# A change to a kernel

A Trainium2 kernel in Tile. Each change is traced through the code before it is run; then its result is given, and at the end why.

## The inputs

From the reference program:

~~~python
D_MODEL = 1024
BATCH = 1
SEQ = 512
DEPTH = 2
GRID_W = 64
Q_BLOCK = 128
ROPE_THETA = 10000.0
EPS = 1e-6
GQA_HEADS = 8
GQA_KV_HEADS = 2
GQA_GROUP = GQA_HEADS // GQA_KV_HEADS
GQA_HEAD_DIM = 64
GQA_WIDTH = GQA_HEADS * GQA_HEAD_DIM
GQA_KV_WIDTH = GQA_KV_HEADS * GQA_HEAD_DIM
MLA_HEADS = 8
MLA_Q_RANK = 256
MLA_KV_RANK = 128
MLA_NOPE_DIM = 64
MLA_ROPE_DIM = 32
MLA_V_DIM = 64
MLA_QK_DIM = MLA_NOPE_DIM + MLA_ROPE_DIM
MLA_WIDTH = MLA_HEADS * MLA_V_DIM
MIX_WIDTH = GQA_WIDTH + MLA_WIDTH
IN_SIZES = (GQA_WIDTH, GQA_KV_WIDTH, GQA_KV_WIDTH, MLA_Q_RANK, MLA_KV_RANK + MLA_ROPE_DIM)
IN_WIDTH = sum(IN_SIZES)
IN_OFFSETS = tuple(int(v) for v in np.cumsum(IN_SIZES)[:-1])
MEM_TOKENS = 256
MEM_HEADS = 4
MEM_HEAD_DIM = 128
MEM_WIDTH = MEM_HEADS * MEM_HEAD_DIM
N_EXPERTS = 16
EXPERT_FF = 512
EC_CAPACITY_FACTOR = 2
kernel_name = "hybrid_gqa_mla_memxattn_ecmoe_encoder"
_drawn_inputs = setup_inputs
def setup_inputs(seed: int = 0) -> dict:
    key = jax.random.key(seed)
    ks = iter(jax.random.split(key, 32))
    L = DEPTH
    def w(shape, fan_in):
        return jax.random.normal(next(ks), shape, jnp.float32) * fan_in ** -0.5
    def gain(shape):
        return 1.0 + 0.02 * jax.random.normal(next(ks), shape, jnp.float32)
    return {
        "x": jax.random.normal(next(ks), (BATCH, SEQ, D_MODEL), jnp.float32),
        "mem": jax.random.normal(next(ks), (BATCH, MEM_TOKENS, D_MODEL), jnp.float32),
        "ln_mix": gain((L, D_MODEL)),
        "w_in": w((L, D_MODEL, IN_WIDTH), D_MODEL),
        "gqa_q_norm": gain((L, GQA_HEAD_DIM)),
        "gqa_k_norm": gain((L, GQA_HEAD_DIM)),
        "mla_q_norm": gain((L, MLA_Q_RANK)),
        "mla_kv_norm": gain((L, MLA_KV_RANK)),
        "w_q_b": w((L, MLA_Q_RANK, MLA_HEADS * MLA_QK_DIM), MLA_Q_RANK),
        "w_kv_b": w((L, MLA_KV_RANK, MLA_HEADS * (MLA_NOPE_DIM + MLA_V_DIM)), MLA_KV_RANK),
        "out_norm_gqa": gain((L, GQA_WIDTH)),
        "out_norm_mla": gain((L, MLA_WIDTH)),
        "w_o": w((L, MIX_WIDTH, D_MODEL), MIX_WIDTH),
        "ln_mem": gain((L, D_MODEL)),
        "ln_mem_kv": gain((L, D_MODEL)),
        "w_mem_q": w((L, D_MODEL, MEM_WIDTH), D_MODEL),
        "w_mem_kv": w((L, D_MODEL, 2 * MEM_WIDTH), D_MODEL),
        "w_mem_o": w((L, MEM_WIDTH, D_MODEL), MEM_WIDTH),
        "ln_ffn": gain((L, D_MODEL)),
        "w_router": w((L, D_MODEL, N_EXPERTS), D_MODEL),
        "w_gate": w((L, N_EXPERTS, D_MODEL, EXPERT_FF), D_MODEL),
        "w_up": w((L, N_EXPERTS, D_MODEL, EXPERT_FF), D_MODEL),
        "w_down": w((L, N_EXPERTS, EXPERT_FF, D_MODEL), EXPERT_FF),
        "ln_final": gain((D_MODEL,)),
    }
def setup_inputs(seed=0):
    import zlib
    import numpy as np
    out = dict(_drawn_inputs(seed))
    spreads = {}
    factors = {'gqa_q_norm': 4.102,
     'gqa_k_norm': 3.811,
     'mla_q_norm': 3.646,
     'out_norm_gqa': 3.047,
     'out_norm_mla': 3.247,
     'ln_mem': 8.0,
     'ln_mem_kv': 8.0,
     'ln_ffn': 3.802,
     'ln_final': 2.922}
    for name, (base, spread) in spreads.items():
        noise = np.random.default_rng([zlib.crc32(name.encode()), seed]).standard_normal(out[name].shape)
        drawn = base * np.exp(spread * noise) if base else spread * noise
        out[name] = __import__('jax').numpy.asarray(drawn.astype(out[name].dtype))
    for name, factor in factors.items():
        out[name] = (out[name] * factor).astype(out[name].dtype)
    return out
~~~

## The kernel

This version passes the check below. Parts that the changes do not touch are left out, as marked.

~~~python
from contextlib import ExitStack
import numpy as np
import concourse.bass as bass
import concourse.tile as tile
from concourse import mybir
from concourse._compat import with_exitstack
F32 = mybir.dt.float32
F32R = mybir.dt.float32r
AF = mybir.ActivationFunctionType
ALU = mybir.AluOpType
AX = mybir.AxisListType
PSUM = bass.MemoryType.PSUM
P = 128
D = 1024
S = 512
L = 2
NB = S // P
ND = D // P
EPS = 1e-6
NE = 16
CAP = 64
FF = 512
EW_KEEP = 2
EW_A = 21
EW_B = (1, 8, 9, 0, 2, 3, 4, 5, 6, 10, 11, 12, 7)
NK0 = 1
V0 = 3
AFTER = 11
WARM_FROM = (8, 0)
WARM = 2
WARM_F = 15
XA = (2, 4)
MT = 6
MEM_EARLY = [0, 0, 2, 2]
OUT_EARLY = 3
KEEP_A = 2
KEEP_B = 1
RT = 3
MN = 7
MS = 10
FL_A = 1
P_BUFS = 5
B4 = 11
LA = 4
FO_SPLIT = 4
W_PRIO = 20
PT_M, PT_U, PT_N = 4, (1,), 64
POOL_M, POOL_U, POOL_N = 2, (1,), 64
EVAC_A = [(0, 1), (0, 3), (1, 1), (1, 3)]
EVAC = [(0, 1), (0, 3), (1, 1), (1, 3)]
EARLY = [(2, 2), (3, 0), (3, 2)]
@with_exitstack
def kernel_body(ctx: ExitStack, tc: tile.TileContext, a: dict, out: bass.AP):
    nc = tc.nc
    const = ctx.enter_context(tc.tile_pool(name="const", bufs=1))
    ew = ctx.enter_context(tc.tile_pool(name="ew", bufs=EW_KEEP))
    kt = ctx.enter_context(tc.tile_pool(name="kt", bufs=2))
    ps = ctx.enter_context(tc.tile_pool(name="ps", bufs=8, space=PSUM))
    hbm = ctx.enter_context(tc.tile_pool(name="hbm", bufs=1, space=bass.MemoryType.DRAM))
    uid = [0]
    def nm(s):
        uid[0] += 1
        return f"{s}_{uid[0]}"
    def bank():
        return ps.tile([P, 512], F32, tag="ps", name=nm("ps"))
    x = const.tile([P, NB, D], F32, name="x")
    ident = const.tile([P, P], F32, name="ident")
    nc.scalar.dma_start(ident, a["ident"])
    gains = const.tile([P, L, 43], F32, name="gains")
    nc.scalar.dma_start(gains, a["gains"])
    xd = a["x"].rearrange("(b p) d -> p b d", p=P)
    def load_x(i):
        nc.sync.dma_start(x[:, :, i * 256:i * 256 + 256], xd[:, :, i * 256:i * 256 + 256])
    mhalf = const.tile([P, 16], F32, name="mhalf")
    nc.gpsimd.memset(mhalf, -0.5)
    ones = const.tile([P, 1], F32, name="ones")
    nc.gpsimd.memset(ones, 1.0)
    iota = const.tile([P, S], F32, name="iota")
    fold = const.tile([P, NE], F32, name="fold")
    def late_constants():
        nc.sync.dma_start(iota, a["iota"])
        nc.sync.dma_start(fold, a["fold"])
    G_MIX, G_MEM, G_MKV, G_FFN, G_CQ, G_CKV, G_OG, G_OM = 0, 8, 16, 24, 32, 34, 35, 39
    def gain(l, base, i):
        return gains[:, l, base + i:base + i + 1]
    def rstd(pool, ss, n, width, tag="rs", eps=EPS):
        v = pool.tile([P, n], F32, tag=tag + "v", name=nm("var"), bufs=2)
        nc.vector.tensor_scalar(v, ss, 1.0 / width, eps, op0=ALU.mult, op1=ALU.add)
        r = pool.tile([P, n], F32, tag=tag, name=nm("rstd"), bufs=2)
        nc.gpsimd.tensor_tensor(out=r, in0=v, in1=mhalf[:, :n], op=ALU.pow)
        return r
    def split(dst_hi, dst_lo, src, scale=1.0):
        if isinstance(scale, float) and scale == 1.0:
            i = nc.scalar.copy(dst_hi, src)
            nc.vector.tensor_tensor(out=dst_lo, in0=src, in1=dst_hi.bitcast(F32), op=ALU.subtract)
        else:
            i = nc.scalar.activation(dst_hi, src, AF.Copy, scale=scale)
            nc.vector.scalar_tensor_tensor(out=dst_lo, in0=src, scalar=scale, in1=dst_hi.bitcast(F32),
                                           op0=ALU.mult, op1=ALU.subtract)
        return i
    class Weights:
        def __init__(self, pool, chunks):
            self.pool, self.chunks, self.made, self.dma, self.i = pool, chunks, [], [], 0
        def make(self, ahead):
            while len(self.made) < min(self.i + ahead, len(self.chunks)):
                src, nk, n = self.chunks[len(self.made)]
                raw = self.pool.tile([P, 2, 512], F32, tag="raw", name=nm("raw"), bufs=3)
                hi = self.pool.tile([P, 2, 512], F32R, tag="whi", name=nm("whi"), bufs=2)
                lo = self.pool.tile([P, 2, 512], F32R, tag="wlo", name=nm("wlo"), bufs=2)
                self.dma.append(nc.sync.dma_start(raw[:, :nk, :n], src))
                with tc.high_priority(offset=W_PRIO):
                    split(hi[:, :nk, :n], lo[:, :nk, :n], raw[:, :nk, :n])
                self.made.append((hi, lo))
        def get(self):
            self.make(2)
            self.i += 1
            return self.made[self.i - 1]
    def mm3(o, lh, ll, rh, rl, start, stop):
        nc.tensor.matmul(o, lh, rh, start=start, stop=False)
        nc.tensor.matmul(o, ll, rh, start=False, stop=False)
        nc.tensor.matmul(o, lh, rl, start=False, stop=stop)
    def square_sum(pool, junk, ss, src, n, scale=1.0):
        j = pool.tile([P, 512], mybir.dt.bfloat16, tag="junk", name=nm("junk"), bufs=1) if junk is None else junk
        nc.scalar.activation(j[:, :n], src, AF.Square, scale=scale, accum_out=ss)
    class Norm:
        def __init__(self, src):
            self.src = src
            self.ss = const.tile([P, NB, 2], F32, tag="nss", name=nm("nss"), bufs=3)
            self.v = const.tile([P, NB], F32, tag="nv", name=nm("nv"), bufs=3)
            self.r = const.tile([P, NB], F32, tag="nr", name=nm("nr"), bufs=3)
        def half(self, b, n, pool, junk=None):
            square_sum(pool, junk, self.ss[:, b, n:n + 1], self.src(b)[:, n * 512:(n + 1) * 512], 512)
        def rstd(self, b):
            ss, v = self.ss[:, b, :], self.v[:, b:b + 1]
            nc.vector.tensor_scalar(v, ss[:, 0:1], 1.0 / D, EPS, op0=ALU.mult, op1=ALU.add)
            nc.vector.scalar_tensor_tensor(out=v, in0=ss[:, 1:2], scalar=1.0 / D, in1=v, op0=ALU.mult, op1=ALU.add)
            self.last = nc.gpsimd.tensor_tensor(out=self.r[:, b:b + 1], in0=v, in1=mhalf[:, :1], op=ALU.pow)
            return self.r[:, b:b + 1]
        def apply(self, b, dst):
            nc.vector.tensor_scalar(dst, self.src(b), self.rstd(b), None, op0=ALU.mult)
    def x_norm():
        return Norm(lambda b: x[:, b, :])
    def softmax_exp(pool, s, n, groups=1, scale=None):
        m = pool.tile([P, groups], F32, tag="smm", name=nm("smm"), bufs=6)
        nc.vector.tensor_reduce(out=m, in_=s.rearrange("p (g n) -> p g n", g=groups), axis=AX.X, op=ALU.max, negate=True)
        if scale is not None:
            nc.vector.tensor_scalar(m, m, scale, None, op0=ALU.mult)
        p = pool.tile([P, 512], F32, tag="P", name=nm("P"), bufs=P_BUFS)
        z = pool.tile([P, groups], F32, tag="smz", name=nm("smz"), bufs=6)
        for g in range(groups):
            nc.scalar.activation(p[:, g * n:(g + 1) * n], s[:, g * n:(g + 1) * n], AF.Exp,
                                 bias=m[:, g:g + 1], scale=1.0 if scale is None else scale,
                                 accum_out=z[:, g:g + 1])
        return p, z
    def softmax_div(pool, p, z, n, groups=1, pool_engine=False):
        rz = pool.tile([P, groups], F32, tag="smr", name=nm("smr"), bufs=6)
        nc.vector.reciprocal(out=rz, in_=z)
        if pool_engine:
            nc.gpsimd.tensor_tensor(out=p, in0=p, in1=rz.broadcast_to([P, n]), op=ALU.mult)
            return
        for g in range(groups):
            pg = p[:, g * n:(g + 1) * n]
            nc.vector.tensor_scalar(pg, pg, rz[:, g:g + 1], None, op0=ALU.mult)
    ahead = {}
    ks2 = [[2 * i, 2 * i + 1] for i in range(4)]
    for l in range(L):
        core_s, mix_s = ExitStack(), ExitStack()
        cp = core_s.enter_context(tc.tile_pool(name=f"core{l}", bufs=1, reuse_waits="tile"))
        ap = mix_s.enter_context(tc.tile_pool(name=f"mix{l}", bufs=1, reuse_waits="tile"))
        def b4(shape, dt, n):
            return cp.tile(shape, dt, tag="b4", name=nm(n), bufs=B4)
# ... lines 172 to 180 left out
        W = Weights(cp, chunks)
        def gemm_tok(his, los, ks, n, post=()):
            acc = [bank() for _ in range(NB)]
            nk = sum(len(k) for k in ks)
            for ci, kk in enumerate(ks):
                wh, wl = W.get()
                for b in range(NB):
                    bs = slice(b * P, (b + 1) * P)
                    for j, k in enumerate(kk):
                        mm3(acc[b][:, :n], his[k][:, bs], los[k][:, bs], wh[:, j, :n], wl[:, j, :n], k == 0, k == nk - 1)
                    if (ci, b) in post:
                        post[ci, b]()
            return acc
        def transposed(xn, nblk, base, kper, also=None, lazy=False):
            his, los = [], []
            def more():
                th = b4([P, kper, nblk * P], F32R, "hTh")
                tl = b4([P, kper, nblk * P], F32R, "hTl")
                for i in range(kper):
                    d = len(his)
                    pt = bank()
                    for b in range(nblk):
                        nc.tensor.transpose(pt[:, b * P:(b + 1) * P], xn(b)[:, d * P:(d + 1) * P], ident)
                    split(th[:, i, :], tl[:, i, :], pt[:, :nblk * P], gain(l, base, d))
                    if also is not None:
                        also(d, pt[:, :nblk * P])
                    his.append(th[:, i, :])
# ... lines 208 to 213 left out
        def x_transposed(base, lazy=False):
            return transposed(lambda b: x[:, b, :], NB, base, 2, lazy=lazy)
# ... lines 216 to 225 left out
        mix_norm, ev = x_norm(), ap.tile([P, NB], F32, tag="ev", name=nm("ev"))
        def mix_rstd():
            for b in range(NB):
                for n in range(2):
                    mix_norm.half(b, n, cp)
                mix_norm.rstd(b)
            nc.vector.tensor_scalar(ev, mix_norm.v, EPS, None, op0=ALU.mult)
        tabs = {}
        qkg = ap.tile([P, 128], F32, tag="qkg", name=nm("qkg"))
        rope_m = ap.tile([P, 2, NB, 32], F32, tag="rope_m", name=nm("rope_m"))
        def rope_tables():
# ... lines 237 to 240 left out
            rope_g = ap.tile([P, 2, NB, 64], F32, tag="rope", name=nm("rope_g"))
            nc.sync.dma_start(rope_g, a["rope_g"])
            for nme, goff, sc in (("q", 0, 0.125), ("k", 64, 1.0)):
                g1 = ap.tile([P, 64], F32, tag="g1" + nme, name=nm("g1"))
                nc.gpsimd.tensor_scalar(g1, qkg[:, goff:goff + 64], sc, None, op0=ALU.mult)
                tcos = ap.tile([P, NB, 64], F32, tag="tc" + nme, name=nm("tc"))
                tsin = ap.tile([P, NB, 64], F32, tag="ts" + nme, name=nm("ts"))
# ... lines 248 to 255 left out
        qk = ap.tile([P, NB, 768], F32, tag="u12", name=nm("qk"))
        vg = ap.tile([P, NB, 128], F32, tag="vg", name=nm("vg"))
        cq = ap.tile([P, NB, 416], F32, tag="cq", name=nm("cq"))
        def rope_heads(pt, b, dst, nh, tab):
            w = nh * 64
            pt = pt[:, :w]
            j = ap.tile([P, 384], F32, tag="rsq", name=nm("rsq"))
            nc.scalar.square(j[:, :w], pt)
            ss = ap.tile([P, 8], F32, tag="rss", name=nm("rss"), bufs=2)
# ... lines 265 to 269 left out
            t1 = ap.tile([P, 384], F32, tag="rt1", name=nm("rt1"), bufs=RT)
            t1v = t1[:, :w].rearrange("p (h d) -> p h d", d=64)
            nc.vector.tensor_tensor(out=t1v, in0=pv, in1=tcos[:, b:b + 1, :].broadcast_to([P, nh, 64]), op=ALU.mult)
            t2 = ap.tile([P, 384], F32, tag="rt2", name=nm("rt2"), bufs=2)
# ... lines 274 to 280 left out
            def scale():
                for d in dst:
                    nc.vector.tensor_tensor(out=d, in0=t1v, in1=r.unsqueeze(2).broadcast_to([P, nh, 64]), op=ALU.mult)
            late.append(scale)
        late = []
        def flush(keep):
            while len(late) > keep:
                late.pop(0)()
        def q_cols(b, h0, nh):
            return [qk[:, b, h0 * 64:(h0 + nh) * 64].rearrange("p (h d) -> p h d", d=64)]
# ... lines 291 to 293 left out
        def evac_a(b):
            kc = qk[:, b, 512:768].rearrange("p (h r d) -> p h r d", h=2, r=2)
            rope_heads(acc_a[b][:, 0:128], b, [kc[:, :, r, :] for r in range(2)], 2, tabs["k"])
            rope_heads(acc_a[b][:, 256:384], b, q_cols(b, 0, 2), 2, tabs["q"])
            flush(KEEP_A)
            nc.scalar.activation(vg[:, b, :], acc_a[b][:, 128:256], AF.Copy, scale=mix_norm.r[:, b:b + 1])
# ... lines 300 to 304 left out
        def evac_b(b):
            rope_heads(acc_b[b], b, q_cols(b, 2, 6), 6, tabs["q"])
            flush(KEEP_B if b < NB - 1 else 0)
        class Unit:
            pass
        def stage_a(u):
            u.p, u.z = softmax_exp(cp, u.pair.score(u.r, u.qb), S)
        def stage_a2(u):
            softmax_div(cp, u.p, u.z, S, pool_engine=u.i % POOL_M in POOL_U and u.i < POOL_N)
        def stage_b(u):
            if u.w % 4 == 0:
                u.pair.pt = [b4([P, NB, 256], F32, "PT") for _ in range(2)]
            u.pt = u.pair.pt
            pt = bank()
            for tb in range(NB):
                nc.tensor.transpose(pt[:, tb * P:(tb + 1) * P], u.p[:, tb * P:(tb + 1) * P], ident)
            qs = slice(u.qb % 2 * P, u.qb % 2 * P + P)
            copy = nc.vector.tensor_copy if u.i % PT_M in PT_U and u.i < PT_N else nc.scalar.copy
            copy(u.pt[u.r][:, :, qs], pt.rearrange("p (t q) -> p t q", t=NB))
        def stage_c(u):
# ... lines 325 to 330 left out
            for tb in range(NB):
                for r in range(2):
                    nc.tensor.matmul(o[r * 64:r * 64 + 64, qs], u.pair.v(r, tb), u.pt[r][:, tb, :],
                                     start=tb == 0, stop=tb == NB - 1)
            if u.w == 7:
                u.pair.grp.add(o)
        class Group:
            def __init__(self, gbase, norm=None):
                self.gbase, self.norm, self.h, self.l, self.sq = gbase, norm, [], [], None
            def add(self, o):
                t = b4([P, 2, S], F32R, "oT")
                split(t[:, 0, :], t[:, 1, :], o, gain(l, self.gbase, len(self.h)))
                self.h.append(t[:, 0, :])
                self.l.append(t[:, 1, :])
                s2 = ap.tile([P, S], F32, tag="osq", name=nm("osq"), bufs=2)
                nc.scalar.square(s2, o)
                if self.sq is None:
                    self.sq = s2
                else:
                    nc.gpsimd.tensor_tensor(out=self.sq, in0=self.sq, in1=s2, op=ALU.add)
            def block(self, n, b):
# ... lines 352 to 355 left out
                for k in range(4):
                    wh, wl = self.w[k // 2]
                    mm3(acc, self.h[k][:, bs], self.l[k][:, bs], wh[:, k % 2, :], wl[:, k % 2, :], k == 0, k == 3)
                if n == 0 and b == 0:
                    pss = bank()
                    for i in range(NB):
                        nc.tensor.matmul(pss[:, i:i + 1], self.sq[:, i * P:(i + 1) * P], ones[:, 0:1], start=True,
                                         stop=True)
                    self.r = rstd(cp, pss[:, 0:NB], NB, 512, tag="ro")
                xs = x[:, b, n * 512:(n + 1) * 512]
                nc.vector.scalar_tensor_tensor(out=xs, in0=acc, scalar=self.r[:, b:b + 1], in1=xs,
                                               op0=ALU.mult, op1=ALU.add)
                if self.norm is not None:
                    self.norm.half(b, n, cp)
            def pieces(self):
                return [lambda n=n, b=b: self.block(n, b) for n in range(2) for b in range(NB)]
# ... lines 372 to 378 left out
        def prep_kk():
            kk = ap.tile([P, 2, 2, S], F32R, tag="k8", name=nm("kk"), bufs=2)
            st["kk"] = kk
            for h in range(2):
                pk = bank()
                for b in range(NB):
                    nc.tensor.transpose(pk[:, b * P:(b + 1) * P], qk[:, b, 512 + h * P:512 + h * P + P], ident)
                split(kk[:, h, 0, :], kk[:, h, 1, :], pk)
        def prep_q(hp):
            pq = bank()
            for b in range(NB):
                nc.tensor.transpose(pq[:, b * P:(b + 1) * P], qk[:, b, hp * P:(hp + 1) * P], ident)
            t = ap.tile([P, 2, S], F32R, tag="qm4", name=nm("qs"), bufs=4)
            for r in range(2):
                split(t[r * 64:r * 64 + 64, r, :], t[64 - r * 64:128 - r * 64, r, :], pq[r * 64:r * 64 + 64, :])
            st["q", hp] = t
        def pair_g(hp):
            pr = Pair()
            t, kk, kvh = st["q", hp], st["kk"], hp // 2
            def score(r, qb):
                s = bank()
                for i in range(2):
                    nc.tensor.matmul(s, t[:, r, qb * P:(qb + 1) * P], kk[:, kvh, i, :], start=i == 0, stop=i == 1)
                return s
            pr.score, pr.v, pr.grp = score, (lambda r, tb: vg[:, tb, kvh * 64:kvh * 64 + 64]), grp_g
            return pr
        def kr_rows():
            km = ap.tile([P, 2, 2, S], F32R, tag="k8", name=nm("km"), bufs=2)
            pt = bank()
            for b in range(NB):
                nc.tensor.transpose(pt[:96, b * P:(b + 1) * P], cq[:, b, 320:416], ident)
            for i in range(2):
                split(km[64:96, i, 0, :], km[64:96, i, 1, :], pt[64:96, :])
            st.setdefault("km", []).append(km)
        def mla_t():
            st["cqh"], st["cql"] = [], []
            for d in range(2):
                pt = bank()
                for b in range(NB):
                    nc.tensor.transpose(pt[:, b * P:(b + 1) * P], cq[:, b, d * P:(d + 1) * P], ident)
                t = b4([P, 2, S], F32R, "cqT")
                split(t[:, 0, :], t[:, 1, :], pt, gain(l, G_CQ, d))
# ... lines 421 to 424 left out
            for b in range(NB):
                nc.tensor.transpose(pt[:, b * P:(b + 1) * P], cq[:, b, 256:384], ident)
            split(ckvT[:, 0, :], ckvT[:, 1, :], pt, gain(l, G_CKV, 0))
            st["ckvT"] = ckvT
        def mla_q(g, b):
            if g == 0 and b == 0:
                st["qm"] = ap.tile([P, NB, 8, 96], F32, tag="u12", name=nm("qm"))
# ... lines 432 to 443 left out
            t1 = ap.tile([P, 4, 32], F32, tag="mt1", name=nm("mt1"), bufs=2)
            t2 = ap.tile([P, 4, 32], F32, tag="mt2", name=nm("mt2"), bufs=2)
# ... lines 446 to 451 left out
        def mla_kv_load():
            st["kvraw"] = b4([P, 2, 512], F32, "kvraw")
            nc.sync.dma_start(st["kvraw"], a["w_kv_b"][l])
        def mla_kv():
            wkh = b4([P, 2, 512], F32R, "wk")
            wvh = b4([P, 2, 512], F32R, "wv")
            raw = st["kvraw"]
            split(wkh[:, 0, :], wkh[:, 1, :], raw[:, 0, :])
            split(wvh[:, 0, :], wvh[:, 1, :], raw[:, 1, :])
            st["wkh"], st["wvh"] = wkh, wvh
            st["vm"] = ap.tile([P, NB, 512], F32, tag="vm", name=nm("vm"))
        def mla_v(b):
            acc = bank()
            bs = slice(b * P, (b + 1) * P)
            ckvT, wvh, vm = st["ckvT"], st["wvh"], st["vm"]
            mm3(acc, ckvT[:, 0, bs], ckvT[:, 1, bs], wvh[:, 0, :], wvh[:, 1, :], True, True)
            nc.scalar.copy(vm[:, b, :], acc)
        def prep_mk(hp):
            km, wkh, ckvT = st["km"][hp % 2], st["wkh"], st["ckvT"]
            pk = bank()
            hs = slice(hp * P, hp * P + P)
            mm3(pk, wkh[:, 0, hs], wkh[:, 1, hs], ckvT[:, 0, :], ckvT[:, 1, :], True, True)
            for i in range(2):
                split(km[0:64, i, 0, :], km[0:64, i, 1, :], pk[i * 64:i * 64 + 64, :])
        def prep_mq(h):
            qm = st["qm"]
            pq = bank()
            for b in range(NB):
                nc.tensor.transpose(pq[:96, b * P:(b + 1) * P], qm[:, b, h, :], ident)
            t = ap.tile([P, 2, S], F32R, tag="qm4", name=nm("qmT"), bufs=4)
            split(t[:96, 0, :], t[:96, 1, :], pq[:96, :], msc)
            st["qm", h] = t
        def pair_m(hp):
            pr = Pair()
            ts = [st["qm", 2 * hp + r] for r in range(2)]
            km, vm = st["km"][hp % 2], st["vm"]
            def score(r, qb):
                s = bank()
                bs = slice(qb * P, (qb + 1) * P)
                mm3(s, ts[r][:96, 0, bs], ts[r][:96, 1, bs], km[:96, r, 0, :], km[:96, r, 1, :], True, True)
                return s
            pr.score, pr.grp = score, grp_m
            pr.v = lambda r, tb: vm[:, tb, (2 * hp + r) * 64:(2 * hp + r) * 64 + 64]
            return pr
        hooks = {}
        def at(i, f):
            hooks.setdefault(i, []).append(f)
# ... lines 499 to 517 left out
        def mem_prelude():
            mn = [b4([P, D], F32, "mn") for _ in range(2)]
            norm = Norm(lambda b: mn[b])
            for b in range(2):
                nc.sync.dma_start(mn[b], a["mem"][:, b, :])
            for b in range(2):
                for n in range(2):
                    norm.half(b, n, cp)
                norm.apply(b, mn[b])
            mem_in["n"] = mn
        class Stream:
            def __init__(self, makers, hooks):
                self.makers, self.hooks, self.units, self.t = makers, hooks, [], 0
                self.n = 8 * len(makers)
# ... lines 532 to 550 left out
            def finish(self):
                last = max(self.n + LA, max(self.hooks))
                while self.t <= last:
                    self.step()
# ... lines 555 to 560 left out
        css = ap.tile([P, 2, NB], F32, tag="css", name=nm("css"))
# ... lines 562 to 564 left out
        def mla_sums(b):
            for i, sl in enumerate((slice(0, 256), slice(256, 384))):
                j = ap.tile([P, 256], F32, tag="cjunk", name=nm("cjunk"))
                c = cq[:, b, sl]
                nc.vector.scalar_tensor_tensor(out=j[:, :c.shape[-1]], in0=c, scalar=1.0, in1=c, op0=ALU.mult,
                                               op1=ALU.mult, accum_out=css[:, i, b:b + 1])
        def mla_norm():
            st["rq"] = rstd(ap, css[:, 0, :], NB, 256, tag="rcq")
            st["rkv"] = rstd(ap, css[:, 1, :], NB, 128, tag="rckv")
            kt1 = ap.tile([P, NB, 32], F32, tag="kt1", name=nm("kt1"))
            kt2 = ap.tile([P, NB, 32], F32, tag="kt2", name=nm("kt2"))
            kr = cq[:, :, 384:416]
            nc.gpsimd.tensor_tensor(out=kt1, in0=kr, in1=rope_m[:, 0], op=ALU.mult)
            nc.gpsimd.tensor_tensor(out=kt2[:, :, 0:16], in0=kr[:, :, 16:32], in1=rope_m[:, 1, :, 0:16], op=ALU.mult)
            nc.gpsimd.tensor_tensor(out=kt2[:, :, 16:32], in0=kr[:, :, 0:16], in1=rope_m[:, 1, :, 16:32], op=ALU.mult)
            nc.gpsimd.tensor_tensor(out=kr, in0=kt1, in1=kt2, op=ALU.add)
        def mla_scale(b):
            nc.vector.tensor_scalar(cq[:, b, 256:384], cq[:, b, 256:384], st["rkv"][:, b:b + 1], None, op0=ALU.mult)
# ... lines 583 to 594 left out
        ewa = moe.enter_context(tc.tile_pool(name=f"ewa{l}", bufs=EW_A, side="right", reuse_waits="tile"))
        def ring_tile():
            return ewa.tile([P, 1024], F32, tag="ew", name=nm("ew"), bufs=EW_A)
# ... lines 598 to 601 left out
            def next_gain(d, pt):
                nc.scalar.activation(mt[d // 4][:, d % 4, :], pt, AF.Copy, scale=gain(l + 1, G_MKV, d))
# ... lines 604 to 637 left out
        def out_part(n, b, ks):
            if n not in wo:
                wo[n] = [W.get() for _ in range(2)]
            if (n, b) not in early:
                early[n, b] = bank()
            acc = early[n, b]
            bs = slice(b * P, (b + 1) * P)
            for k in ks:
                wh, wl = wo[n][k // 2]
                mm3(acc, oh[k][:, bs], ol[k][:, bs], wh[:, k % 2, :], wl[:, k % 2, :], k == 0, k == 3)
            return acc
        def mem_step(i):
            if i < len(units):
# ... lines 651 to 653 left out
                for r in range(2):
                    nc.tensor.matmul(s[:, r * 256:r * 256 + 256], qT[2 * hp + r][:, bs], kT[:, 2 * hp + r, :],
                                     start=True, stop=True)
                probs[i] = softmax_exp(cp, s, 256, groups=2, scale=mem_norm.r[:, qb:qb + 1])
# ... lines 658 to 668 left out
            for j in range(4):
                nc.tensor.transpose(pt[:, j * P:(j + 1) * P], p[:, j * P:(j + 1) * P], ident)
            nc.scalar.copy(pts[0][:, :, bs], pt[:, 0:256].rearrange("p (m q) -> p m q", m=2))
            nc.vector.tensor_copy(pts[1][:, :, bs], pt[:, 256:512].rearrange("p (m q) -> p m q", m=2))
            if qb == NB - 1:
# ... lines 674 to 676 left out
                for r in range(2):
                    o = bank()
                    for m in range(2):
                        nc.tensor.matmul(o, vv[:, m, (2 * hp + r) * P:(2 * hp + r + 1) * P], pts[r][:, m, :],
                                         start=m == 0, stop=m == 1)
                    t = b4([P, 2, S], F32R, "oTm")
# ... lines 683 to 709 left out
        def next_keys(ks):
            if ks[0] == 0:
                t = kt.tile([P, 1024], F32, tag="kt", name=nm("kT"), bufs=2)
# ... lines 713 to 715 left out
            for k in ks:
                for h in range(4):
                    nc.tensor.matmul(acc[h][:, :256], wmk[k // 2][:, k % 2, h * P:(h + 1) * P], mt[k // 4][:, k % 4, :],
                                     start=k == 0, stop=k == ND - 1)
            if ks[-1] == ND - 1:
                for h in range(4):
                    nc.scalar.copy(ahead["kT"][:, h, :], acc[h][:, :256])
        def next_values(steps):
            for i in steps:
                if i == 0:
                    ahead["vacc"] = [bank() for _ in range(2)]
                k, m = i // 2, i % 2
                nc.tensor.matmul(ahead["vacc"][m], mt[k // 4][:, k % 4, m * P:(m + 1) * P], wmv[k // 2][:, k % 2, :],
                                 start=k == 0, stop=k == ND - 1)
        def next_values_out():
            t = kt.tile([P, 1024], F32, tag="kt", name=nm("vv"), bufs=2)
            ahead["vv"] = t.rearrange("p (m n) -> p m n", m=2)
            for m in range(2):
                nc.scalar.copy(ahead["vv"][:, m, :], ahead["vacc"][m])
        ffn_norm = x_norm()
        wr = cp.tile([P, ND, NE], F32, tag="wr", name=nm("wr"))
        nc.sync.dma_start(wr, a["wr"][:, l])
        wrg = cp.tile([P, ND, 32], F32, tag="wrg", name=nm("wrg"))
# ... lines 739 to 742 left out
        lgt = cp.tile([P, NB, P], F32, tag="P", name=nm("lgt"), bufs=P_BUFS)
        aff = const.tile([P, NB, 32], F32, tag="aff", name=nm("aff"))
        nc.gpsimd.memset(aff[:, :, NE:32], 0.0)
        xrows = hbm.tile([S, D], F32, name=f"xrows{l}")
        def out_block(n, b):
            acc = out_part(n, b, (2, 3) if (n, b) in early else range(4))
            xs = x[:, b, n * 512:(n + 1) * 512]
            nc.vector.tensor_tensor(out=xs, in0=acc, in1=xs, op=ALU.add)
            ffn_norm.half(b, n, cp)
            if n == 1:
                ffn_norm.rstd(b)
        ht = {}
        def features(n, b):
            if n == 0:
                ht[b] = b4([P, ND, P], F32, "rht")
            pt = bank()
            for i in range(4):
                d = n * 4 + i
                nc.tensor.transpose(pt[:, i * P:(i + 1) * P], x[:, b, d * P:(d + 1) * P], ident)
            src = pt.rearrange("p (d t) -> p d t", d=4)
            nc.scalar.copy(ht[b][:, n * 4:n * 4 + 2, :], src[:, 0:2])
            nc.vector.tensor_copy(ht[b][:, n * 4 + 2:n * 4 + 4, :], src[:, 2:4])
        def logits(n, b):
            if n == 0:
                plg[b] = bank()
            for j in range(4):
                d = n * 4 + j
                nc.tensor.matmul(plg[b][32 * j:32 * j + 32, 0:P], wrg[:, d, :], ht[b][:, d, :], start=n == 0, stop=n == 1)
            if n == 1:
                nc.scalar.copy(lgt[:, b, :], plg[b][:, 0:P])
        def scaled(b):
            nc.tensor.matmul(plg[b][:, P:P + NE], lgt[:, b, :], fold, start=True, stop=True)
        def affinity(b):
            lg, r = plg[b][:, P:P + NE], ffn_norm.r[:, b:b + 1]
            m = cp.tile([P, 1], F32, tag="am", name=nm("am"), bufs=2)
            nc.vector.tensor_reduce(out=m, in_=lg, axis=AX.X, op=ALU.max, negate=True)
            nc.vector.tensor_scalar(m, m, r, None, op0=ALU.mult)
            z = cp.tile([P, 1], F32, tag="az", name=nm("az"), bufs=2)
            plg["e"] = nc.scalar.activation(aff[:, b, 0:NE], lg, AF.Exp, bias=m, scale=r, accum_out=z)
            rz = cp.tile([P, 1], F32, tag="ar", name=nm("ar"), bufs=2)
            nc.vector.reciprocal(out=rz, in_=z)
            nc.vector.tensor_scalar(aff[:, b, 0:NE], aff[:, b, 0:NE], rz, None, op0=ALU.mult)
        def turned(b):
            if b == 0:
                plg["T"] = bank()
            h, c = 32 * (b // 2), b % 2 * P
            nc.tensor.matmul(plg["T"][h:h + 32, c:c + P], aff[:, b, :], ident, start=True, stop=True)
        def rows_out(b):
            for n in range(2):
                t = cp.tile([P, 512], F32, tag="P", name=nm("xn"), bufs=P_BUFS)
                ns = slice(n * 512, n * 512 + 512)
                with tc.issue_after(plg["e"].ins):
                    nc.scalar.activation(t, x[:, b, ns], AF.Copy, scale=ffn_norm.r[:, b:b + 1])
                with tc.issue_after(ffn_norm.last.ins):
                    nc.gpsimd.dma_start(xrows[b * P:(b + 1) * P, ns], t)
        order = [(n, b) for n in range(2) for b in range(NB)]
        for i in range(len(order) + 3):
            if i < len(order):
                out_block(*order[i])
            if 0 <= i - 1 < len(order):
                features(*order[i - 1])
            if 0 <= i - 2 < len(order):
                logits(*order[i - 2])
            if 0 <= i - 3 - NB < NB:
                scaled(i - 3 - NB)
                affinity(i - 3 - NB)
            if i - 4 >= NB:
                turned(i - 4 - NB)
        if l < L - 1:
            next_keys(range(NK0))
        turned(NB - 1)
        for b in range(NB):
            rows_out(b)
        pT = plg["T"]
        core_s.close()
        ewb = [moe.enter_context(tc.tile_pool(name=f"ewb{l}_{n}", bufs=1, reuse_waits="tile")) for n in range(len(EW_B))]
        mp = moe.enter_context(tc.tile_pool(name=f"moe{l}", bufs=1, reuse_waits="tile"))
        tk = mp.tile([64, 1024], F32, tag="xg", name=nm("tk"), bufs=3)
        wk, m8 = tk[:, 0:256], tk[:, 256:256 + CAP]
        at8 = mp.tile([64, CAP], mybir.dt.uint32, name=nm("at8"))
        tok = mp.tile([P, NE // 2], F32, name=nm("tok"))
        gate = mp.tile([P, NE // 2], F32, name=nm("gate"))
        row = mp.tile([P, NE // 2], mybir.dt.int32, name=nm("row"))
        if l < L - 1:
            next_keys(range(NK0, ND))
        idle = bank()
        def warm(behind, n):
            nc.tensor.matmul(idle[:8, 0:P], behind, ident[:behind.shape[0], :], start=True, stop=True)
            for _ in range(n):
                nc.tensor.matmul(idle[:, 0:256], x[:, 0, 0:P], x[:, 0, 0:256], start=True, stop=True)
        for i in range(CAP // 8):
            src, best = wk if i else pT[0:64, 0:256], m8[:, 8 * i:8 * i + 8]
            nc.vector.max(out=best, in_=src)
            nc.vector.max_index(out=at8[:, 8 * i:8 * i + 8], in_max=best, in_values=src)
            if i < CAP // 8 - 1:
                nc.vector.match_replace(out=wk, in_to_replace=best, in_values=src, imm_value=-1.0)
            if WARM_FROM[l] <= i < CAP // 8 - 1:
                warm(best, WARM)
        c = [tk[0:NE, 320 + CAP * i:320 + CAP * i + CAP] for i in range(5)]
        m2, t1, t2, dt, later = c
        nc.scalar.copy(m2, m8[32:32 + NE, ::-1])
        nc.vector.tensor_copy(t1, at8[0:NE, :])
        nc.vector.tensor_scalar(t2, at8[32:32 + NE, ::-1], float(S // 2), None, op0=ALU.add)
        nc.vector.tensor_tensor(out=later, in0=m2, in1=m8[0:NE, :], op=ALU.is_gt)
        nc.vector.tensor_tensor(out=dt, in0=t2, in1=t1, op=ALU.subtract)
        nc.vector.tensor_tensor(out=dt, in0=dt, in1=later, op=ALU.mult)
        nc.vector.tensor_tensor(out=t1, in0=t1, in1=dt, op=ALU.add)
        nc.vector.tensor_tensor(out=m2, in0=m2, in1=m8[0:NE, :], op=ALU.max)
        if l < L - 1:
            next_values(range(V0))
        pk = bank()
        for j, src in enumerate((t1, m2)):
            for i in range(2):
                placed = nc.tensor.matmul(pk[i * 64:i * 64 + 64, j * 8:j * 8 + 8], src, ident[0:NE, i:NE:2],
                                          start=True, stop=True)
        nc.vector.tensor_copy(row, pk[:, 0:8])
        nc.scalar.copy(tok, pk[:, 0:8])
        nc.scalar.copy(gate, pk[:, 8:16])
        use, prev = [], None
        for p in range(NE // 2 + 1):
            def pair(q, cs):
                use.extend((2 * q + i, c) for c in cs for i in range(2))
            if p < NE // 2:
                pair(p, range(4))
            if prev is not None:
                pair(prev, range(8, 12))
            if p < NE // 2:
                pair(p, range(4, 8))
            prev = p
        pre = 10 if l < L - 1 else 0
        ring = [(ew, "ew", EW_KEEP)] * EW_KEEP + [(ewa, "ew", EW_A)] * (EW_A - pre) + [(kt, "kt", 2)] * (2 if l > 0 else 0)
        early = len(ring)
        ring += [(ewb[n], "ew", 1) for n in EW_B]
        ring += [(ewa, "ew", EW_A)] * pre
        once = {len(ring): (mp, "y", 2), len(ring) + 1: (mp, "y", 2)}
        where, order = {}, []
        for u in range(len(ring) + len(once)):
            if u not in once:
                where[u] = ring[len(order)]
                order.append(u)
        loaded, used, fetched = {}, [0], []
        def load(u, slot):
            src = a["moe"][l, use[u][0], use[u][1]]
            if len(slot) == 2:
                parts = [pool.tile([P, 512], F32, tag=tag, name=nm("ew"), bufs=bufs) for pool, tag, bufs in slot]
                for i in range(2):
                    nc.sync.dma_start(parts[i], src[:, i * 512:i * 512 + 512])
            else:
                pool, tag, bufs = slot
                t = pool.tile([P, 1024], F32, tag=tag, name=nm("ew"), bufs=bufs)
                fetched.append(nc.sync.dma_start(t, src))
                parts = [t[:, i * 512:i * 512 + 512] for i in range(2)]
            loaded[u] = parts
        with tc.issue_after(W.dma[AFTER].ins):
            for u in order[:early]:
                load(u, where[u])
        for u in sorted([*once, *order[early:]]):
            with tc.issue_after(fetched[-1].ins):
                load(u, once[u] if u in once else where[u])
        def chunk(e, c):
            u = used[0]
            used[0] += 1
            assert use[u] == (e, c)
            if u not in loaded:
                load(u, ring[(u - len(ring) - len(once)) % len(ring)])
            return loaded.pop(u)
        class Experts:
            pass
        prs = [Experts() for _ in range(NE // 2)]
        for p, e in enumerate(prs):
            e.p = p
        def features_of(e, n):
            if n == 0:
                e.xg = mp.tile([P, ND, P], F32, tag="xg", name=nm("xg"), bufs=3)
            pt = bank()
            for i in range(4):
                d = n * 4 + i
                nc.tensor.transpose(pt[:, i * P:(i + 1) * P], e.rows[:, d * P:(d + 1) * P], ident)
            for i in range(4):
                d = n * 4 + i
                if e.p == 0 and i % 2:
                    nc.vector.tensor_scalar(e.xg[:, d, :], pt[:, i * P:(i + 1) * P], gain(l, G_FFN, d), None, op0=ALU.mult)
                else:
                    nc.scalar.activation(e.xg[:, d, :], pt[:, i * P:(i + 1) * P], AF.Copy, scale=gain(l, G_FFN, d))
        def selection(e):
            e.sel = mp.tile([P, S], F32R, tag="sel", name=nm("sel"), bufs=2)
            nc.vector.tensor_scalar(e.sel, iota, tok[:, e.p:e.p + 1], None, op0=ALU.is_equal)
        def fetch(e):
            e.rows = mp.tile([P, D], F32, tag="rows", name=nm("rows"), bufs=2)
            nc.gpsimd.indirect_dma_start(out=e.rows, out_offset=None, in_=xrows,
                                         in_offset=bass.IndirectOffsetOnAxis(ap=row[:, e.p:e.p + 1], axis=0))
        turn = [placed]
        def in_turn(*args, **kw):
            with tc.issue_after(turn[0].ins):
                turn[0] = nc.tensor.matmul(*args, **kw)
        def up_half(e, acc, w, kc):
            for j in range(4):
                k = kc * 4 + j
                if j % 2 == 0:
                    ch = [chunk(2 * e.p + i, w * 4 + k // 2) for i in range(2)]
                for i in range(2):
                    in_turn(acc[i * 64:i * 64 + 64, :], e.xg[:, k, i * 64:i * 64 + 64],
                            ch[i][j % 2], start=k == 0, stop=k == 7)
        def hid_t(e):
            pH = bank()
            for f in range(4):
                nc.tensor.transpose(pH[:, f * P:(f + 1) * P], e.hid[:, f * P:(f + 1) * P], ident)
            e.y = []
            e.hT = mp.tile([P, 4, P], F32, tag="sg", name=nm("hT"), bufs=1)
            nc.scalar.copy(e.hT, pH.rearrange("p (f s) -> p f s", f=4))
        def down(e, n, parts=(0, 1)):
            if parts[0] == 0:
                e.py = bank()
            for c in parts:
                ch = [chunk(2 * e.p + i, 8 + 2 * n + c) for i in range(2)]
                for j in range(2):
                    f = 2 * c + j
                    for i in range(2):
                        in_turn(e.py[i * 64:i * 64 + 64, :], e.hT[:, f, i * 64:i * 64 + 64], ch[i][j],
                                start=f == 0, stop=f == 3)
            if parts[-1] == 1:
                t = mp.tile([P, 2, 512], F32R, tag="y", name=nm("y"), bufs=2)
                e.last = split(t[:, 0, :], t[:, 1, :], e.py)
                e.y.append((t[:, 0, :], t[:, 1, :]))
        def scatter(e, n):
            last = l == L - 1 and e.p == NE // 2 - 1
            for b in range(NB):
                ns = slice(n * 512, n * 512 + 512)
                o = bank()
                sl = e.sel[:, b * P:(b + 1) * P]
                for i in range(2):
                    nc.tensor.matmul(o, sl, e.y[n][i], start=i == 0, stop=i == 1)
                nc.vector.tensor_tensor(out=x[:, b, ns], in0=o, in1=x[:, b, ns], op=ALU.add)
                if last and n == 0:
                    if b == 0:
                        e.out = []
                    pool, tag, bufs = ring[(len(use) + b - len(ring) - len(once)) % len(ring)]
                    e.out.append(pool.tile([P, D], F32, tag=tag, name=nm("ew"), bufs=bufs))
                    nc.gpsimd.tensor_tensor(out=e.out[b][:, ns], in0=x[:, b, ns], in1=lnf[:, ns], op=ALU.mult)
                elif last:
                    half(b, 1)
                    last_norm.rstd(b)
                    final(b, e.out[b])
        def half(b, n):
            last_norm.half(b, n, mp, mp.tile([P, 1024], F32, tag="xg", name=nm("junk"), bufs=3))
        def final(b, o):
            r = last_norm.r[:, b:b + 1]
            nc.scalar.activation(o[:, 0:512], o[:, 0:512], AF.Copy, scale=r)
            nc.vector.scalar_tensor_tensor(out=o[:, 512:1024], in0=x[:, b, 512:1024], scalar=r, in1=lnf[:, 512:1024],
                                           op0=ALU.mult, op1=ALU.mult)
            if FO_SPLIT > b:
                nc.sync.dma_start(out[b * P:(b + 1) * P, :], o)
            else:
                for n in range(2):
                    nc.sync.dma_start(out[b * P:(b + 1) * P, n * 512:n * 512 + 512], o[:, n * 512:n * 512 + 512])
        last_norm = x_norm()
        prev = None
        for e in prs[:2]:
            fetch(e)
        if l < L - 1:
            with tc.issue_after(placed.ins):
                next_values(range(V0, 2 * ND))
        else:
            warm(tok, WARM_F)
        for n in range(2):
            features_of(prs[0], n)
        if l < L - 1:
            next_values_out()
        for e in prs:
            end = e.p == NE // 2 - 1
            ag = bank()
            up_half(e, ag, 0, 0)
            if prev is not None:
                hid_t(prev)
            if not end:
                features_of(prs[e.p + 1], 0)
            up_half(e, ag, 0, 1)
            if prev is not None:
                for n in range(2):
                    down(prev, n)
            au = bank()
            up_half(e, au, 1, 0)
            if not end:
                features_of(prs[e.p + 1], 1)
                if e.p + 2 < NE // 2:
                    fetch(prs[e.p + 2])
            if prev is not None and not end:
                for n in range(2):
                    scatter(prev, n)
            if not end:
                selection(e)
            up_half(e, au, 1, 1)
            if end:
                scatter(prev, 0)
            sg = mp.tile([P, FF], F32, tag="sg", name=nm("sg"), bufs=1)
            nc.scalar.activation(sg, ag, AF.Silu)
            nc.vector.scalar_tensor_tensor(out=sg, in0=au, scalar=gate[:, e.p:e.p + 1], in1=sg, op0=ALU.mult,
                                           op1=ALU.mult)
            e.hid = sg
            before, prev = prev, e
        hid_t(e)
        scatter(before, 1)
        selection(e)
        if l == L - 1:
            lnf = mp.tile([P, D], F32, tag="rows", name=nm("lnf"), bufs=2)
            nc.scalar.dma_start(lnf, a["lnf"])
        down(e, 0)
        down(e, 1, (0,))
        scatter(e, 0)
        down(e, 1, (1,))
        if l == L - 1:
            with tc.issue_after(e.last.ins):
                for b in range(NB):
                    half(b, 0)
        scatter(e, 1)
        moe.close()
def _rope_tables(rot):
    axis = rot // 2
    row = np.repeat(np.arange(S // 64, dtype=np.float32), 64)
    col = np.tile(np.arange(64, dtype=np.float32), S // 64)
    inv = np.float32(10000.0) ** (-np.arange(0, axis, 2, dtype=np.float32) / np.float32(axis))
    ang = np.concatenate([row[:, None] * inv[None, :], col[:, None] * inv[None, :]], axis=-1).astype(np.float32)
    c, s = np.cos(ang), np.sin(ang)
    t = np.stack([np.concatenate([c, c], -1), np.concatenate([-s, s], -1)])
    return np.ascontiguousarray(t.reshape(2, NB, P, rot).transpose(2, 0, 1, 3)).astype(np.float32)
def _layout(i):
    def kchunk(w, nk):
        l, k, n = w.shape
        return np.ascontiguousarray(w.reshape(l, k // (P * nk), nk, P, n).transpose(0, 1, 3, 2, 4))
    def cols(g):
        return g.reshape(L, -1, P)
    a = {}
    a["x"] = np.ascontiguousarray(i["x"].reshape(S, D))
    a["mem"] = np.ascontiguousarray(i["mem"].reshape(2, P, D).transpose(1, 0, 2))
    g = np.concatenate([cols(i[n]) for n in ("ln_mix", "ln_mem", "ln_mem_kv", "ln_ffn", "mla_q_norm", "mla_kv_norm",
                                             "out_norm_gqa", "out_norm_mla")], axis=1)
    a["gains"] = np.ascontiguousarray(g.transpose(2, 0, 1))
    qk = np.concatenate([i["gqa_q_norm"], i["gqa_k_norm"]], axis=1)
    a["qkg"] = np.ascontiguousarray(np.broadcast_to(qk[None], (P, L, 128)))
    a["lnf"] = np.ascontiguousarray(np.broadcast_to(i["ln_final"][None], (P, D)))
    a["wr"] = np.ascontiguousarray(i["w_router"].reshape(L, ND, P, NE).transpose(2, 0, 1, 3))
    a["rope_g"] = _rope_tables(64)
    a["rope_m"] = _rope_tables(32)
    a["iota"] = np.ascontiguousarray(np.broadcast_to(np.arange(S, dtype=np.float32)[None], (P, S)))
    a["ident"] = np.eye(P, dtype=np.float32)
    a["fold"] = np.tile(np.eye(32, NE, dtype=np.float32), (4, 1))
    w = i["w_in"]
    a["w_in_a"] = kchunk(np.concatenate([w[:, :, 512:768], w[:, :, 0:128]], axis=2), 2)
    a["w_in_b"] = kchunk(w[:, :, 128:512], 2)
    a["w_in_c"] = kchunk(w[:, :, 768:1184], 2)
    a["w_q_b"] = np.concatenate([kchunk(i["w_q_b"][:, :, g * 384:g * 384 + 384], 2) for g in range(2)], axis=1)
    kv = i["w_kv_b"].reshape(L, P, 8, 2, 64)
    a["w_kv_b"] = np.ascontiguousarray(kv.transpose(0, 1, 3, 2, 4).reshape(L, P, 2, 512))
    wo = i["w_o"].reshape(L, 2, 2, 2, P, 2, 512)
    a["w_o"] = np.ascontiguousarray(wo.transpose(0, 1, 5, 2, 4, 3, 6))
    a["w_mem_q"] = kchunk(i["w_mem_q"], 2)
    a["w_mem_k"] = kchunk(i["w_mem_kv"][:, :, 0:512], 2)
    a["w_mem_v"] = kchunk(i["w_mem_kv"][:, :, 512:1024], 2)
    wm = i["w_mem_o"].reshape(L, 2, 2, P, 2, 512)
    a["w_mem_o"] = np.ascontiguousarray(wm.transpose(0, 4, 1, 3, 2, 5))
    moe = np.empty((L, NE, 12, P, 1024), np.float32)
    for n, name in enumerate(("w_gate", "w_up")):
        m = i[name].reshape(L, NE, 4, 2, P, FF).transpose(0, 1, 2, 4, 3, 5)
        moe[:, :, 4 * n:4 * n + 4] = m.reshape(L, NE, 4, P, 1024)
    m = i["w_down"].reshape(L, NE, 2, 2, P, 2, 512).transpose(0, 1, 5, 2, 4, 3, 6)
    moe[:, :, 8:12] = m.reshape(L, NE, 4, P, 1024)
    a["moe"] = moe
    return a
def kernel(**inputs):
    import concourse.bacc as bacc
    from concourse.bass_utils import run_bass_kernel_spmd
    arrays = _layout({k: np.asarray(v) for k, v in inputs.items()})
    nc = bacc.Bacc("TRN2", target_bir_lowering=False, num_devices=1)
    aps = {k: nc.dram_tensor(k, v.shape, mybir.dt.from_np(v.dtype), kind="ExternalInput").ap()
           for k, v in arrays.items()}
    out = nc.dram_tensor("out", (S, D), F32, kind="ExternalOutput").ap()
    with tile.TileContext(nc) as tc:
        kernel_body(tc, aps, out)
    r = run_bass_kernel_spmd(nc, [arrays], core_ids=[0])
    return r.results[0]["out"].reshape(1, S, D)
~~~

## The check

Each version is built for the chip and then run in the instruction-level simulator with its race detector on. The run must end, and the outputs must be finite and agree with the reference within bounds. A version can fail by a data race, a semaphore race, a deadlock, NaN or inf, wrong values, a read of memory that it has not written, or a refusal by the build. The simulator fills memory that was never written with NaN and refuses most reads of bytes that still belong to an earlier tile. Tile gives a tile its slot at its first write; tiles of one tag take their slots in the order in which the code first writes them, while other ready work may be reordered; a deadlock over slots is found when the kernel is built.

## Change 1, to the kernel above

~~~diff
--- before.py
+++ after.py
@@ -911,13 +911,18 @@
         prs = [Experts() for _ in range(NE // 2)]
         for p, e in enumerate(prs):
             e.p = p
+        turn = [placed]
+        def in_turn(*args, **kw):
+            with tc.issue_after(turn[0].ins):
+                turn[0] = nc.tensor.matmul(*args, **kw)
         def features_of(e, n):
             if n == 0:
                 e.xg = mp.tile([P, ND, P], F32, tag="xg", name=nm("xg"), bufs=3)
             pt = bank()
             for i in range(4):
                 d = n * 4 + i
-                nc.tensor.transpose(pt[:, i * P:(i + 1) * P], e.rows[:, d * P:(d + 1) * P], ident)
+                with tc.issue_after(turn[0].ins):
+                    turn[0] = nc.tensor.transpose(pt[:, i * P:(i + 1) * P], e.rows[:, d * P:(d + 1) * P], ident)
             for i in range(4):
                 d = n * 4 + i
                 if e.p == 0 and i % 2:
@@ -931,10 +936,6 @@
             e.rows = mp.tile([P, D], F32, tag="rows", name=nm("rows"), bufs=2)
             nc.gpsimd.indirect_dma_start(out=e.rows, out_offset=None, in_=xrows,
                                          in_offset=bass.IndirectOffsetOnAxis(ap=row[:, e.p:e.p + 1], axis=0))
-        turn = [placed]
-        def in_turn(*args, **kw):
-            with tc.issue_after(turn[0].ins):
-                turn[0] = nc.tensor.matmul(*args, **kw)
         def up_half(e, acc, w, kc):
             for j in range(4):
                 k = kc * 4 + j
@@ -946,7 +947,8 @@
         def hid_t(e):
             pH = bank()
             for f in range(4):
-                nc.tensor.transpose(pH[:, f * P:(f + 1) * P], e.hid[:, f * P:(f + 1) * P], ident)
+                with tc.issue_after(turn[0].ins):
+                    turn[0] = nc.tensor.transpose(pH[:, f * P:(f + 1) * P], e.hid[:, f * P:(f + 1) * P], ident)
             e.y = []
             e.hT = mp.tile([P, 4, P], F32, tag="sg", name=nm("hT"), bufs=1)
             nc.scalar.copy(e.hT, pH.rearrange("p (f s) -> p f s", f=4))
@@ -971,7 +973,7 @@
                 o = bank()
                 sl = e.sel[:, b * P:(b + 1) * P]
                 for i in range(2):
-                    nc.tensor.matmul(o, sl, e.y[n][i], start=i == 0, stop=i == 1)
+                    in_turn(o, sl, e.y[n][i], start=i == 0, stop=i == 1)
                 nc.vector.tensor_tensor(out=x[:, b, ns], in0=o, in1=x[:, b, ns], op=ALU.add)
                 if last and n == 0:
                     if b == 0:
@@ -1026,12 +1028,15 @@
                 features_of(prs[e.p + 1], 1)
                 if e.p + 2 < NE // 2:
                     fetch(prs[e.p + 2])
-            if prev is not None and not end:
+            if prev is not None and not end and e.p > 1:
                 for n in range(2):
                     scatter(prev, n)
             if not end:
                 selection(e)
             up_half(e, au, 1, 1)
+            if e.p == 1:
+                for n in range(2):
+                    scatter(prev, n)
             if end:
                 scatter(prev, 0)
             sg = mp.tile([P, FF], F32, tag="sg", name=nm("sg"), bufs=1)
~~~

### Trace

1. The hunks, in order.
 - `turn = [placed]` and `in_turn` move above `features_of`; the body is identical and no buffer is touched.
 - The four transposes in `features_of` (a `ps` bank, reading `e.rows`) now sit in `tc.issue_after(turn[0].ins)` and become `turn[0]`.
 - The old definition is deleted.
 - `hid_t`: its four transposes (bank `pH`, reading `e.hid`, tag "sg") join the chain.
 - `scatter`: its two matmuls per block (bank `o`, reading `e.sel` and `e.y[n]`, tags "sel" and "y") become `in_turn`.
 - The loop: `scatter(prev, n)` for `e.p == 1` moves from before `selection(e)` to after `up_half(e, au, 1, 1)`. Other trips keep their place.
 - No tile is added and no shape or bufs value changes, so no space sum is needed.

2. Names. `turn` and `in_turn` are closures made before any call to `features_of`. The first call is `features_of(prs[0], n)`, well after `placed` is bound by the loop over `pk`. `turn[0].ins` now needs `nc.tensor.transpose` to return an instruction. `placed = nc.tensor.matmul(...)` shows this for matmul, and the skill describes a PE transpose as a MATMUL with transpose mode on. No printed line uses a transpose's return value, so a small builder risk stays open. All the chained instructions are on the tensor engine, so each edge is between instructions of one engine.

3. What the chain now demands. Every gate, up and down matmul, feature transpose, hidden transpose and scatter matmul runs in code order on PE. The danger is a chain member that needs a slot freed only by a later member. Each tag is tested for this.

4. Tag "y" (bufs=2). `once = {len(ring): (mp, "y", 2), len(ring) + 1: ...}` puts two weight units into the "y" slots, and their first writes precede any `t` in `down`.
 - Layer 0: ring = 2 + 11 + 0 = 13, plus 13 = 26, plus 10 = 36, so the units are 36 and 37.
 - Layer 1: 2 + 21 + 2 = 25, plus 13 = 38, so the units are 38 and 39.
 - Consumption order: expert pair 0 takes 0–15; pair 1's gate takes 16–23; `down(prs[0])` takes 24–31; pair 1's up takes 32–39.
 - In `up_half(e, au, 1, 1)`, k=4 takes units 36 and 37, and k=6 takes 38 and 39.
 So in both layers both "y" slots are freed by `up_half(prs[1], au, 1, 1)`, and pair 0's y tiles can be written only after that.

5. Does scatter of pair 0 then close a cycle? Had it stayed before `up_half(e, au, 1, 1)` as a chain member, it would: scatter needs y, y needs the slot, the slot needs a later chain member. The last hunk moves exactly this trip: `if e.p == 1: for n in range(2): scatter(prev, n)` after the half. `e.p > 1` removes the earlier call, and at `e.p == 0` `prev is None`. At trip 1 `prev` is still pair 0, since `before, prev = prev, e` comes later. Each pair is still scattered once.

6. What else lies between `down(prs[0])` and that half on the chain? `up_half(e, au, 1, 0)` and the transposes of `features_of(prs[2], 1)`. Do these need pair 0's y copy to have run?
 - The y copies run on ScalarE, and they may sit ahead of the feature evacuations in its FIFO.
 - The transposes themselves need only a bank and `rows`. The evacuation fills xg of pair 2, first read by `up_half(prs[2], ...)`, after trip 1.
 - Banks in flight at that point, at worst: ag, the first feature bank, two `e.py` banks waiting on the y copy, au, the second feature bank. That is six of eight.
 - pT, pk and `vacc` have their last readers earlier in code order, and `next_values` does not hang on the chain.
 The half can therefore run and the "y" slots come free.

7. Tag "sel" (bufs=2). In trip 1 `selection(prs[1])` now precedes scatter of pair 0 in the code. sel 0 and sel 1 are two tiles for two slots. sel 2 is written in trip 2 after the scatter of pair 0 has been issued. At the end, `selection(prs[7])` takes sel 5's slot, whose scatter ran in trip 6.

8. Later trips, for example trip 4: `down(prs[3])` writes y into slots read by the scatter of pair 2, which sits in trip 3, earlier on the chain. The scatter of pair 3 follows `features_of(prs[5], 1)` and precedes `up_half(prs[4], au, 1, 1)`. No "y" slot holds weights any more, because later units use `ring[(u - len(ring) - len(once)) % len(ring)]`, which excludes the once entries. No cycle.

9. Tag "sg" (bufs=1): hid, then hT, then the next sg. `hid_t(prev)` transposes read hid, the hT copy takes the slot after them, `down(prev)` reads hT, and the next `sg` comes at trip end. All chain members fall in that order. hid needs `au` of the earlier trip, finished before `hid_t`.

10. Tags "rows" (2) and "xg" (3). `fetch(prs[e.p + 2])` takes the slot of rows e, last read by `features_of(prs[e])` a trip earlier. xg of pair 2 takes the slot of `tk`, whose last PE reader is `placed`, the chain's root. xg of pair 3, in trip 2, takes that of pair 0, whose last reader is `up_half(prs[0], au, 1, 1)`. All point backwards.

11. The last trip and tail. Trip 7: `scatter(prev, 0)` after the half, then `hid_t(e)`, `scatter(before, 1)`, `selection(e)`, `down(e, 0)`, `down(e, 1, (0,))`, `scatter(e, 0)`, `down(e, 1, (1,))`.
 - y(7,0) takes the slot of y(6,0), read by the earlier scatter; y(7,1) takes that of y(6,1).
 - The open group in `e.py` spans `scatter(e, 0)`, but scatter's `o` is another tile and so another bank. The skill says `first_mm` clears bits only in the bank that holds its output, so the partial sum survives.
 - In layer 1 the `e.out` tiles take ring positions 152 % 38 = 0 to 3, while units 190 and 191, loaded later in the code, take 36 and 37, in separate pools. No crossing.

12. Weight units as chain inputs. In layer 0, units 26–35 wait for the ten `pre` slots that the memory keys and values use. `next_values(range(V0, 2 * ND))` precedes the chain in code and depends only on `placed`, so it and the earlier `next_keys` free them without waiting for a chain member. Part of `next_keys` is left out; the diff does not touch it.

13. Values and races. Each x block still receives the same additions in pair order. Cross-engine waits come from tracked accesses; the new edges only narrow the order on one engine. No new read appears, so nothing unwritten is reached.

14. Weighing. The riskiest access is the scatter of pair 0, whose y shares slots with weight units 36/37 or 38/39. The line `if e.p == 1:` after `up_half(e, au, 1, 1)` closes it. What remains is the transpose's return value and unseen scheduler detail. The forecast is that the version passes.

Verdict before the run: it passes the check (chance of passing: 88 in 100).

### Result

The version passed the check. It also gave the right result on a Trainium2 chip.

## Why change 1 passed

A near version deadlocked:

~~~text
DeadlockException: Deadlock detected!
Tile sel_1115_4448 (needed by I-4449, InstTensorScalarPtr from kernel.py::934) is waiting for a slot of tag 'sel' of pool 'moe0' (bufs=2); all of that tag's slots are held by sel_1049_4154, sel_1071_4279.
Tile y_1057_4210 (needed by I-4211, InstTensorCopy from kernel.py::94) is waiting for a slot of tag 'y' of pool 'moe0' (bufs=2); all of that tag's slots are held by ew_1032_4055, ew_1033_4057.
Tile rows_1152_4585 (needed by I-4588, InstDMACopy from kernel.py::937) is waiting for a slot of tag 'rows' of pool 'moe0' (bufs=2); all of that tag's slots are held by rows_1062_4243, rows_1106_4412.
[cut]
~~~

From that version to this one:

~~~diff
--- before.py
+++ after.py
@@ -1029,5 +1029,5 @@
                 if e.p + 2 < NE // 2:
                     fetch(prs[e.p + 2])
-            if prev is not None and not end:
+            if prev is not None and not end and e.p > 1:
                 for n in range(2):
                     scatter(prev, n)
@@ -1035,4 +1035,7 @@
                 selection(e)
             up_half(e, au, 1, 1)
+            if e.p == 1:
+                for n in range(2):
+                    scatter(prev, n)
             if end:
                 scatter(prev, 0)
~~~

The riskiest place is the first scatter of pair 0. The once entries put two weight units in both slots of tag "y" before any y tile. In layer 0 those are units 36 and 37, which only `up_half(prs[1], au, 1, 1)` reads, at k = 4 and 5. `in_turn` now holds scatter's matmuls in code order on the tensor engine.

In the near version, trip 1 called `scatter(prev, n)` before `up_half(e, au, 1, 1)`. The scatter waited for y, y waited for a slot, and the slot waited for a matmul queued behind the scatter.

The message shows this: `y_1057_4210` waits in pool `moe0` while `ew_1032_4055` and `ew_1033_4057` hold both slots. Counting the tile names, y_1057 is pair 0's first y tile. The other waits follow likely from the same cycle: sel_1115 is trip 2's selection, blocked because pair 0's scatter never read sel_1049; rows_1152 is trip 3's fetch, blocked behind trip 2's transposes.

The two differing hunks break it: `and e.p > 1` drops the early call and `if e.p == 1:` scatters after the half that frees the slots. In the kernel before the change, scatter's matmuls had no `issue_after` edge, so they could be reordered behind that half. The deciding rule is that a held slot frees only after its readers; the holders that the message lists fit it.

The trace in hindsight. The forecast was right. Steps 4 and 5 decided it: units 36 and 37 in layer 0, and 38 and 39 in layer 1, recount correctly, and the cycle step 5 describes for the unmoved scatter is the one the near version's message shows.

Step 12 is false in "depends only on `placed`": `next_values` also reads `mt` and `wmv` and writes the `vacc` banks. Its conclusion that no chain member after `placed` is needed stands, since all three are first written before `placed` in code order, though the lines that make `wmv` are left out.

The pass settles step 2's doubt: `nc.tensor.transpose` returns an instruction with `.ins`. Step 12 rested partly on left-out lines of `next_keys`.

To carry over. When matmuls are forced into code order with `issue_after`, check each one's operand tile: if its slot is still held by another tile, that tile's last reader must not come later in the same order or wait for a matmul that does, including first-trip holders such as the weight units placed in tag "y".
